# A change to a kernel

A Trainium2 kernel in raw Bass. Each change is traced through the code before it is run; then its result is given, and at the end why.

## The inputs

From the reference program:

~~~python
D_MODEL = 1024
BATCH = 1
SEQ = 256
DEPTH = 1
CHUNK = 64
Q_BLOCK = 128
EPS = 1e-6
CONV_WIDTH = D_MODEL
CONV_K = 3
N_HEADS = D_MODEL // 128
QK_NOPE = 128
QK_ROPE = 64
QK_HEAD = QK_NOPE + QK_ROPE
V_HEAD = D_MODEL // N_HEADS
Q_LORA = (3 * D_MODEL) // 8
KV_LORA = D_MODEL // 4
ROPE_BASE = 10000.0
COL_SIZES = (CONV_WIDTH, CONV_WIDTH, CONV_WIDTH, Q_LORA, KV_LORA, QK_ROPE, D_MODEL, D_MODEL)
D_IN_ALL = sum(COL_SIZES)
COL_SPLITS = tuple(int(v) for v in np.cumsum(COL_SIZES)[:-1])
N_GROUPS = 4
EXPERTS_PER_GROUP = 8
N_EXPERTS = N_GROUPS * EXPERTS_PER_GROUP
TOP_K = 2
D_EXPERT = D_MODEL // 4
kernel_name = 'hybrid_conv_mla_hmoe_block'
_drawn_inputs = setup_inputs
def setup_inputs(seed: int = 0) -> dict:
    key = jax.random.key(seed)
    ks = jax.random.split(key, 24)
    f32 = jnp.float32
    nrm = lambda k, shape, s: jax.random.normal(k, shape, f32) * s
    L = DEPTH
    x = jax.random.normal(ks[0], (BATCH, SEQ, D_MODEL), f32)
    c = jax.random.normal(ks[1], (BATCH, D_MODEL), f32)
    offsets = jax.random.randint(ks[2], (BATCH, 1), 0, 4096, dtype=jnp.int32)
    positions = (offsets + jnp.arange(SEQ, dtype=jnp.int32)[None, :]).astype(jnp.int32)
    return {
        'x': x,
        'c': c,
        'positions': positions,
        'w_ada': nrm(ks[3], (L, D_MODEL, 6 * D_MODEL), D_MODEL ** -0.5),
        'b_ada': nrm(ks[4], (L, 6 * D_MODEL), 0.01),
        'norm1_g': 1.0 + nrm(ks[5], (L, D_MODEL), 0.02),
        'w_in': nrm(ks[6], (L, D_MODEL, D_IN_ALL), D_MODEL ** -0.5),
        'conv_w': nrm(ks[7], (L, CONV_K, CONV_WIDTH), CONV_K ** -0.5),
        'q_a_norm_g': 1.0 + nrm(ks[8], (L, Q_LORA), 0.02),
        'w_q_b': nrm(ks[9], (L, Q_LORA, N_HEADS * QK_HEAD), Q_LORA ** -0.5),
        'kv_a_norm_g': 1.0 + nrm(ks[10], (L, KV_LORA), 0.02),
        'w_kv_b': nrm(ks[11], (L, KV_LORA, N_HEADS * (QK_NOPE + V_HEAD)), KV_LORA ** -0.5),
        'q_norm_g': 1.0 + nrm(ks[12], (L, QK_HEAD), 0.02),
        'k_norm_g': 1.0 + nrm(ks[13], (L, QK_HEAD), 0.02),
        'w_o': nrm(ks[14], (L, D_MODEL, D_MODEL), D_MODEL ** -0.5),
        'norm2_g': 1.0 + nrm(ks[15], (L, D_MODEL), 0.02),
        'w_router_group': nrm(ks[16], (L, D_MODEL, N_GROUPS), D_MODEL ** -0.5),
        'b_router_group': nrm(ks[17], (L, N_GROUPS), 0.01),
        'w_router_expert': nrm(ks[18], (L, D_MODEL, N_EXPERTS), D_MODEL ** -0.5),
        'b_router_expert': nrm(ks[19], (L, N_EXPERTS), 0.01),
        'w_exp_gate': nrm(ks[20], (L, N_GROUPS, EXPERTS_PER_GROUP, D_MODEL, D_EXPERT), D_MODEL ** -0.5),
        'w_exp_up': nrm(ks[21], (L, N_GROUPS, EXPERTS_PER_GROUP, D_MODEL, D_EXPERT), D_MODEL ** -0.5),
        'w_exp_down': nrm(ks[22], (L, N_GROUPS, EXPERTS_PER_GROUP, D_EXPERT, D_MODEL), D_EXPERT ** -0.5),
    }
def setup_inputs(seed=0):
    import zlib
    import numpy as np
    out = dict(_drawn_inputs(seed))
    spreads = {}
    factors = {'q_a_norm_g': 8.0,
     'kv_a_norm_g': 8.0,
     'q_norm_g': 8.0,
     'k_norm_g': 8.0,
     'b_router_group': 24.895,
     'b_router_expert': 19.973,
     'norm2_g': 4.406}
    for name, (base, spread) in spreads.items():
        noise = np.random.default_rng([zlib.crc32(name.encode()), seed]).standard_normal(out[name].shape)
        drawn = base * np.exp(spread * noise) if base else spread * noise
        out[name] = __import__('jax').numpy.asarray(drawn.astype(out[name].dtype))
    for name, factor in factors.items():
        out[name] = (out[name] * factor).astype(out[name].dtype)
    return out
~~~

## The kernel

This version passes the check below. Parts that the changes do not touch are left out, as marked.

~~~python
from contextlib import ExitStack
import concourse.bass as bass
from concourse import mybir
F32 = mybir.dt.float32
I32 = mybir.dt.int32
ACT = mybir.ActivationFunctionType
ALU = mybir.AluOpType
AX_X = mybir.AxisListType.X
PI = 3.14159265358979
P = 128
D = 1024
T = 256
KT = D // P
TT = T // P
HEADS = 8
NOPE, ROPE = 128, 64
QK = NOPE + ROPE
QL, KVL = 384, 256
GROUPS, PER_GROUP = 4, 8
EXPERTS = GROUPS * PER_GROUP
FF = 256
SLOTS = 2 * T
WIN = 32
EPS = 1e-6
LOW = -1.0e30
CHUNK = 64
SMALL_WIDTHS = (("b_ada", 48), ("g1", KT), ("g2", KT), ("c", KT), ("g_qa", 3), ("g_kva", 2),
# ... lines 28 to 34 stand in the diff
        out[name] = (at, width)
        at += width
    return out, at
SMALL, N_SMALL = places(SMALL_WIDTHS)
# ... lines 39 to 48 left out
WO_COLS = KT * 4 * P
GU_COLS = 2 * KT * FF
DOWN_COLS = (FF // P) * D
EX_SLOTS = 7
# ... lines 53 to 58 stand in the diff
            return ctx.enter_context(nc.sbuf_tensor(name, shape, dt))
        def sem(name):
            return ctx.enter_context(nc.semaphore(name))
        ps = ctx.enter_context(nc.psum_tensor("ps", [P, 8, 512], F32))
# ... lines 63 to 66 left out
        xT = sb("xT", [P, KT, T])
        act2 = sb("act2", [P, 2 * KT, T])
        hT = act2[:, 0:KT, :]
        merged = act2[:, KT:2 * KT, :]
        h2_rows = merged.rearrange("p (t a) n -> p t (a n)", t=TT)
        small = sb("small", [P, N_SMALL])
        const = sb("const", [P, N_CONST])
        ones = sb("ones", [P, P])
        eps_q = sb("eps_q", [P, 1])
        eps_1 = sb("eps_1", [P, 1])
        c_rep = sb("c_rep", [P, KT, WIN])
        mod = sb("mod", [P, 48])
        a12 = sb("a12", [P, 2, KT])
# ... lines 80 to 83 left out
        work = sb("work", [P, WORK])
        work_at = [0]
        def piece(cols, parts=P):
            a = work_at[0]
            work_at[0] += cols
            assert work_at[0] <= WORK
            return work[0:parts, a:a + cols]
# ... lines 91 to 113 left out
        stat = piece(16)
        posi, posf = q_x.bitcast(I32), k_r
        work_at[0] = 0
        sel = piece(TT * WIN).rearrange("p (t n) -> p t n", t=TT)
        sel_both = piece(4 * WIN).rearrange("p (c t n) -> p c t n", c=2, t=TT)
        rows_sb = piece(T)
        xw = piece(KT * WIN).rearrange("p (k n) -> p k n", k=KT)
        gu_sb = piece(P)
        silu_t = piece(2 * WIN)
        act_t = piece(2 * WIN)
        ycomb = piece(2 * T)
        y_sb, comb = ycomb[:, 0:T], ycomb[:, T:2 * T]
# ... lines 126 to 141 stand in the diff
            if place < len(ex_place):
                return ex_place[place][:, 2 * FF * k:2 * FF * (k + 1)]
            half, at = (split_head, split_tail)[k // (KT // 2)], k % (KT // 2)
            return half[:, 2 * FF * at:2 * FF * (at + 1)]
        def place_down(place):
            return ex_place[place][:, GU_COLS:] if place < len(ex_place) else split_tail[:, GU_COLS // 2:]
        table = sb("table", [1, EXPERTS + 1], I32)
        ada_beside = wex[:, OWN - 1, 0:ADA_COLS]
        ada_rows = wex[:, OWN - 1, GU_COLS:GU_COLS + P]
        def sm(name, i=0, n=None, parts=P):
            a, w = SMALL[name]
            return small[0:parts, a + i:a + i + (n or w)]
        def co(name, parts=P):
            a, w = CONST[name]
            return const[0:parts, a:a + w]
        ident, before = co("ident"), co("before")
        x_landed, small_landed, const_landed, pos_landed = sem("x_landed"), sem("small_landed"), sem("const_landed"), sem("pos_landed")
        mix_landed = [sem("mix_landed0"), sem("mix_landed1")]
        ada_landed = [sem(f"ada_landed{s}") for s in range(4)]
        ada_done = sem("ada_done")
        ex_landed = [sem(f"ex_landed{s}") for s in range(EX_SLOTS)]
        dve_step = sem("dve_step")
        setup_done = sem("setup_done")
        c_ready, xsq_ready, xss_ready, r1_ready = sem("c_ready"), sem("xsq_ready"), sem("xss_ready"), sem("r1_ready")
        h_ready = sem("h_ready")
        lat_ready, lat_sq_ready, lat_ss_ready, lat_rms_ready = sem("lat_ready"), sem("lat_sq_ready"), sem("lat_ss_ready"), sem("lat_rms_ready")
        angles_ready, trig_ready = sem("angles_ready"), sem("trig_ready")
        krope_ready, kswap_ready, lat_norm_ready = sem("krope_ready"), sem("kswap_ready"), sem("lat_norm_ready")
        krot_ready = sem("krot_ready")
        qk_ready, qr_ready, v_ready = sem("qk_ready"), sem("qr_ready"), sem("v_ready")
        sq_ready, sq_joined, v_copied, qx_ready = sem("sq_ready"), sem("sq_joined"), sem("v_copied"), sem("qx_ready")
        kss_ready, qss_ready, swap_ready = sem("kss_ready"), sem("qss_ready"), sem("swap_ready")
        rk_sqrt, qs_sqrt, kq_ready = sem("rk_sqrt"), sem("qs_sqrt"), sem("kq_ready")
        zxc_ready, zx_copied, u_done = sem("zxc_ready"), sem("zx_copied"), sem("u_done")
        s_ready, max_ready, exp_done, p_ready = sem("s_ready"), sem("max_ready"), sem("exp_done"), sem("p_ready")
        zbg_ready, conv_gate_ready, y_done = sem("zbg_ready"), sem("conv_gate_ready"), sem("y_done")
# ... lines 178 to 186 stand in the diff
        y_cleared = sem("y_cleared")
        ada_copied, ada_turned = sem("ada_copied"), sem("ada_turned")
        mod_ready = sem("mod_ready")
        xw_ready, gu_ready, gu_copied, gu_turned = sem("xw_ready"), sem("gu_ready"), sem("gu_copied"), sem("gu_turned")
        silu_done, act_done, down_ready = sem("silu_done"), sem("act_done"), sem("down_ready")
        sel_pair, sel_ready, comb_half, comb_pair, comb_ready, pool_turn = (sem("sel_pair"), sem("sel_ready"), sem("comb_half"), sem("comb_pair"), sem("comb_ready"), sem("pool_turn"))
# ... lines 193 to 198 stand in the diff
        def windows_before(eng, e):
            return eng.value_load(table[0:1, bass.ds(e, 1)], min_val=0, max_val=WINDOWS)
        @block.sync
        def _(sp):
            sp.dma_start(small[:], small_d).then_inc(small_landed, 16)
            def ada_load(n):
                sp.dma_start(wex[:, n, 0:ADA_COLS], ada_d[n]).then_inc(ada_landed[n], 16)
            def split_load(e, part):
                dst, cols = ((split_head, slice(0, GU_COLS // 2)), (split_tail, slice(GU_COLS // 2, GU_COLS + DOWN_COLS)))[part]
                sp.dma_start(dst, ex_d[e][:, cols]).then_inc(ex_landed[EX_SLOTS - 1], 16)
            def expert_load(s, e):
                if s < len(ex_place):
                    sp.dma_start(ex_place[s], ex_d[e]).then_inc(ex_landed[s], 16)
# ... lines 212 to 214 left out
            def ring(n, src):
                if n == 2:
                    sp.wait_ge(lat_ready, 1)
                elif n > 2:
                    sp.wait_ge(v_ready, n - 2)
                sp.dma_start(ring_slot[n % 2][:, 0:src.shape[1]], src).then_inc(mix_landed[n % 2], 16)
# ... lines 221 to 223 left out
            sp.dma_start(xT[:], xT_d).then_inc(x_landed, 16)
            sp.dma_start(const[:], const_d).then_inc(const_landed, 16)
            sp.dma_start(posi, pos_d).then_inc(pos_landed, 16)
# ... lines 227 to 230 left out
            def beside_load(j):
                sp.wait_ge(ada_done, 4 + j)
                sp.dma_start(ada_beside, ada_d[4 + j]).then_inc(ada_landed[3], 16)
            beside_load(0)
            mix_load(1)
            for c in range(HEADS):
# ... lines 237 to 242 left out
                if c + 1 < HEADS:
                    beside_load(c + 1)
            sp.wait_ge(ada_turned, 1 + HEADS)
            expert_load(OWN - 1, OWN - 1)
            last = EX_SLOTS - 1
            sp.wait_ge(merged_ready, HEADS)
            split_load(last, 1)
# ... lines 250 to 256 stand in the diff
                upto = windows_before(sp, e + 1)
                sp.wait_ge(down_ready, upto)
                expert_load(s, e + EX_SLOTS)
            for e in range(EXPERTS - EX_SLOTS):
                next_expert(e % EX_SLOTS, e)
            for m in range(KT):
                sp.wait_ge(out_done, m + 1)
                sp.dma_start(out_d[m], xT[:, m, :]).then_inc(out_stored, 16)
            sp.wait_ge(out_stored, 16 * KT)
        @block.gpsimd
        def _(pool):
            for h in range(HEADS):
                half = slice(ROPE * (h % 2), ROPE * (h % 2 + 1))
                pool.wait_ge(sq_ready, h + 1)
                nc.gpsimd.tensor_tensor(k_sq[0:ROPE, :], k_sq[0:ROPE, :], k_rope_sq[0:ROPE, :], ALU.add).then_inc(sq_joined, 1)
                nc.gpsimd.tensor_tensor(q_sq[half, :], q_sq[half, :], qr_sq[half, :], ALU.add).then_inc(sq_joined, 1)
# ... lines 273 to 276 left out
            with pool.Fori(0, windows_before(pool, EXPERTS)) as n:
# ... lines 278 to 280 left out
                for c in range(2):
                    rows = slice(c * T, (c + 1) * T)
                    nc.gpsimd.tensor_scalar(comb_both[:, rows], slot_row[:, rows], lane_now, None, ALU.is_equal).then_inc(comb_half, 1)
                pool.wait_ge(comb_half, n * 2 + 2)
                pool.sem_inc(pool_turn, 1)
                nc.gpsimd.tensor_scalar(lane_now, lane_now, float(WIN), None, ALU.add).then_inc(comb_pair, 1)
                nc.gpsimd.tensor_tensor(comb_both, comb_both, weight_row, ALU.mult).then_inc(comb_pair, 1)
                pool.wait_ge(comb_pair, n * 2 + 3)
                pool.wait_ge(combined, n + 1)
                nc.gpsimd.tensor_tensor(comb, comb_both[:, 0:T], comb_both[:, T:2 * T], ALU.add).then_inc(comb_ready, 1)
        @block.scalar
        def _(act):
            act.wait_ge(small_landed, 16)
            nc.scalar.activation(c_rep[:], sm("c").unsqueeze(2).broadcast_to([P, KT, WIN]), ACT.Silu).then_inc(c_ready, 1)
            act.wait_ge(x_landed, 16)
            nc.scalar.activation(merged, xT[:], ACT.Square).then_inc(xsq_ready, 1)
# ... lines 297 to 301 left out
            nc.scalar.activation(rms[:, 0:T], ps[:, 3, 0:T], ACT.Sqrt, bias=eps_1[:], scale=1.0 / D).then_inc(r1_ready, 1)
            act.wait_ge(ada_done, 4)
            nc.scalar.copy(act2[:, 8:10, :].rearrange("p a n -> p (a n)"), ps[:, 0, :]).then_inc(ada_copied, 1)
# ... lines 305 to 308 left out
            nc.scalar.activation(k_rope_sq, ps[:, 4, T:2 * T], ACT.Square).then_inc(lat_sq_ready, 1)
            act.wait_ge(lat_ss_ready, 1)
            nc.scalar.activation(rms[:, 0:T], ps[:, 3, 0:T], ACT.Sqrt, bias=eps_1[:], scale=1.0 / QL)
            nc.scalar.activation(rms[:, T:2 * T], ps[:, 3, T:2 * T], ACT.Sqrt, bias=eps_1[:], scale=1.0 / KVL).then_inc(lat_rms_ready, 1)
            def conv_input(h):
                act.wait_ge(zxc_ready, h + 1)
                nc.scalar.copy(zx, ps[:, 5, 0:T]).then_inc(zx_copied, 1)
            def conv_gate(h):
                act.wait_ge(zbg_ready, h + 1)
                nc.scalar.activation(t_gate, ps[:, 6, T:2 * T], ACT.Tanh, scale=0.5).then_inc(conv_gate_ready, 1)
            conv_input(0)
            conv_gate(0)
            for h in range(HEADS):
# ... lines 322 to 328 left out
                act.wait_ge(zgm_ready, h + 1)
                if h > 0:
                    act.wait_ge(merged_ready, h)
                nc.scalar.activation(m_gate, ps[:, 7, 0:T], ACT.Tanh, scale=0.5).then_inc(mla_gate_ready, 1)
                act.wait_ge(v_ready, h + 1)
                nc.scalar.copy(v_sb, ps[:, 2, 0:2 * P].rearrange("p (a b) -> p a b", a=2)).then_inc(v_copied, 1)
                act.wait_ge(kss_ready, h + 1)
                nc.scalar.activation(rk_s, ps[:, 3, 0:T], ACT.Sqrt, bias=eps_1[:], scale=1.0 / QK).then_inc(rk_sqrt, 1)
                act.wait_ge(qss_ready, h + 1)
                nc.scalar.activation(stat[:, 0:2], ps[:, 4, 0:2], ACT.Sqrt, bias=eps_q[:], scale=1.0).then_inc(qs_sqrt, 1)
                if h + 1 < HEADS:
                    conv_input(h + 1)
                act.wait_ge(max_ready, h + 1)
                nc.scalar.activation(probs[:, 0:P], scores[:, 0:P], ACT.Exp, bias=stat[:, 6:7], scale=stat[:, 2:3], accum_out=stat[:, 8:9])
                nc.scalar.activation(probs[:, P:P + T], scores[:, P:P + T], ACT.Exp, bias=stat[:, 7:8], scale=stat[:, 3:4], accum_out=stat[:, 9:10]).then_inc(exp_done, 1)
                act.wait_ge(ada_done, h + 5)
                nc.scalar.copy(ada_rows, ps[:, 0, 0:P]).then_inc(ada_copied, 1)
                if h + 1 < HEADS:
# ... lines 347 to 366 stand in the diff
            nc.scalar.copy(weight_row, ps[:, 2, :]).then_inc(spread_copied, 1)
            act.wait_ge(spread_ready, 2)
            nc.scalar.copy(slot_row, ps[:, 1, :]).then_inc(spread_copied, 1)
            act.wait_ge(y_cleared, 1)
            act.sem_inc(y_copied, 1)
            act.wait_ge(table_ready, 1)
            with act.Fori(0, windows_before(act, EXPERTS)) as n:
                act.wait_ge(gu_turned, n + 1)
                nc.scalar.activation(silu_t, ps[:, 1, 0:2 * WIN], ACT.Silu).then_inc(silu_done, 1)
                act.wait_ge(combined, n + 1)
                act.wait_ge(down_ready, n + 1)
                nc.scalar.copy(y_sb, ps[:, 2, 0:T]).then_inc(y_copied, 1)
        @block.tensor
        def _(pe):
            def mm(out, lhsT, rhs, start, stop, **kw):
                return nc.tensor.matmul(out, lhsT, rhs, start=start, stop=stop, **kw)
# ... lines 383 to 429 left out
            mm(ps[:, 0, 0:T], co("swap"), k_r, True, True).then_inc(kswap_ready, 1)
# ... lines 431 to 433 left out
            conv_tile(0, 4, ps[:, 7, 0:T]).then_inc(zgm_ready, 1)
            pe.wait_ge(lat_norm_ready, 1)
            pe.wait_ge(krot_ready, 1)
            def attend(h):
                pe.wait_ge(pT_copied, h + 1)
                mm(ps[:, 2, T:2 * T], v_sb[:, 0, :], pT[:, 0:T], True, False)
                mm(ps[:, 2, T + P:2 * T], v_sb[:, 1, :], pT[:, T:T + P], False, True).then_inc(o_ready, 1)
            WO_BANK = (5, 6, 7, 1)
# ... lines 442 to 447 stand in the diff
                    if (m, k) == (0, 0) or (m, k) == (4, 0):
                        n = WO0 + m // 4
                        pe.wait_ge(mix_landed[n % 2], 16 * (n // 2 + 1))
                    if (m, k) == (4, 0):
                        pe.wait_ge(mla_gate_ready, HEADS)
                    project(m, k)
                del early[:count]
            for h in range(HEADS):
# ... lines 456 to 458 left out
                if h > 0:
                    pe.wait_ge(kq_ready, h)
                    pe.wait_ge(mod_ready, h)
                for k in range(3):
                    mm(ps[:, 0, 0:T], wq[:, k, :], q_lat[:, k, :], k == 0, k == 2)
                for k in range(2):
# ... lines 465 to 470 stand in the diff
                    last.then_inc(qr_ready, 1)
                if h > 0:
                    attend(h - 1)
                if h + 1 < HEADS:
# ... lines 475 to 488 left out
                mm(ps[:, 3, 0:T], ones[:], k_sq, True, True).then_inc(kss_ready, 1)
# ... lines 490 to 492 left out
                if h % 2 == 0:
                    pe.wait_ge(qx_ready, h // 2 + 1)
                    mm(ps[:, 1, T:2 * T], co("swap"), q_x, True, True).then_inc(swap_ready, 1)
# ... lines 496 to 505 left out
                mm(ps[:, 3, 0:P], q_r[rope, 0:P], k_r[rope, 0:P], False, True)
                mm(ps[:, 3, P:P + T], q_n[:, P:T], k_n, True, False)
                mm(ps[:, 3, P:P + T], q_r[rope, P:T], k_r[rope, :], False, True).then_inc(s_ready, 1)
                pe.wait_ge(ada_landed[3], 16 * h + 32)
                ada_item(ada_beside, ps[:, 0, 0:P]).then_inc(ada_done, 1)
                if h + 1 < HEADS:
                    conv_tile(h + 1, 3, ps[:, 6, T:2 * T]).then_inc(zbg_ready, 1)
                else:
# ... lines 514 to 519 stand in the diff
                else:
                    project_early(8)
                pe.wait_ge(p_ready, h + 1)
                nc.tensor.transpose(ps[:, 4, 0:P], probs[:, 0:P], ident)
                nc.tensor.transpose(ps[:, 4, P:2 * P], probs[:, P:2 * P], ident)
                nc.tensor.transpose(ps[:, 4, 2 * P:3 * P], probs[:, 2 * P:3 * P], ident).then_inc(pT_ready, 1)
            project_early(8)
            attend(HEADS - 1)
            for m in range(8):
                project(m, HEADS - 2)
            pe.wait_ge(merged_ready, HEADS)
# ... lines 531 to 560 stand in the diff
                        last = mm(ps[:, bank, c * T + t * P:c * T + (t + 1) * P], columns[:, c, t:t + 1].broadcast_to([P, P]), ident, True, True)
                last.then_inc(spread_ready, 1)
# ... lines 563 to 569 stand in the diff
            def gather(n):
                pe.wait_ge(sel_ready, n + 1)
                for t in range(TT):
                    for q in range(4):
                        last = mm(ps[q * WIN:(q + 1) * WIN, 3, 0:T], sel[:, t, :], h2_rows[:, t, q * T:(q + 1) * T], t == 0, t == TT - 1)
                last.then_inc(rows_ready, 1)
            def turn_rows(n):
                pe.wait_ge(rows_copied, n + 1)
                nc.tensor.transpose(ps[:, 0, P:2 * P], rows_sb[:, 0:P], ident)
                nc.tensor.transpose(ps[:, 0, 2 * P:3 * P], rows_sb[:, P:T], ident).then_inc(rows_turned, 1)
            def combine(n):
                pe.wait_ge(y_copied, n + 1)
                pe.wait_ge(comb_ready, n + 1)
                for h in range(2):
                    for q in range(4):
                        last = mm(ps[:, 4 + q, h * T:(h + 1) * T], y_sb[q * WIN:(q + 1) * WIN, h * P:(h + 1) * P], comb[q * WIN:(q + 1) * WIN, :],
                                  False, True, skip_group_check=True)
                last.then_inc(combined, 1)
            def window(place, use, n):
                wdn = place_down(place).rearrange("p (f c) -> p f c", f=2)
                pe.wait_ge(ex_landed[place], use * (16 if place < len(ex_place) else 32))
                pe.wait_ge(xw_ready, n + 1)
# ... lines 592 to 597 left out
                nc.tensor.transpose(ps[:, 1, 0:P], gu_sb, ident).then_inc(gu_turned, 1)
# ... lines 599 to 623 left out
        def _(dve):
# ... lines 625 to 628 left out
            def link(ins):
                chain[0] += 1
                ins.then_inc(dve_step, 1)
                dve.wait_ge(dve_step, step_value(chain[0]))
            v.memset(ones[:], 1.0).then_inc(setup_done, 1)
            v.memset(eps_1[:], EPS).then_inc(setup_done, 1)
            v.memset(eps_q[:], EPS * QK).then_inc(setup_done, 1)
            v.memset(u, 0.0).then_inc(setup_done, 1)
# ... lines 637 to 643 stand in the diff
            link(v.tensor_scalar(posf, posf, co("inv_freq"), None, ALU.mult))
            for out, quarter in ((sin_t, 0.0), (cos_t, 0.25)):
                link(v.tensor_scalar(out, posf, 1.0 / (2 * PI), quarter, ALU.mult, ALU.add))
                link(v.tensor_scalar(out, out, MAGIC, None, ALU.add))
                link(v.tensor_scalar(out, out, MAGIC, None, ALU.subtract))
                link(v.scalar_tensor_tensor(rope_t, out, -C1, posf, ALU.mult, ALU.add))
                link(v.scalar_tensor_tensor(rope_t, out, -C2, rope_t, ALU.mult, ALU.add))
                link(v.scalar_tensor_tensor(rope_t, out, -C3, rope_t, ALU.mult, ALU.add))
# ... lines 652 to 665 left out
            for k in range(KT):
                v.tensor_scalar(hT[:, k, :], hT[:, k, :], a12[:, 0, k:k + 1], mod[:, k:k + 1], ALU.mult, ALU.add).then_inc(h_ready, 1)
            dve.wait_ge(lat_sq_ready, 1)
            v.tensor_scalar(k_r, ps[:, 4, T:2 * T], sm("gk_rope"), None, ALU.mult).then_inc(krope_ready, 1)
# ... lines 670 to 674 left out
            v.tensor_tensor(k_rot, k_rot, rope_t, ALU.add).then_inc(krot_ready, 1)
# ... lines 676 to 682 left out
            v.tensor_tensor(stat[:, 15:16], sm("gq_nope"), sm("gk_nope"), ALU.mult).then_inc(lat_norm_ready, 1)
# ... lines 684 to 691 left out
            def conv_gated(h):
                dve.wait_ge(conv_gate_ready, h + 1)
                link(v.scalar_tensor_tensor(conv_t, ps[:, 6, 0:T], 0.5, conv_t, ALU.mult, ALU.mult))
                v.scalar_tensor_tensor(merged[:, h, :], t_gate, 1.0, conv_t, ALU.add, ALU.mult).then_inc(y_done, 1)
            def merge(h):
# ... lines 697 to 700 left out
                v.scalar_tensor_tensor(merged[:, h, :], o_t, 0.5, merged[:, h, :], ALU.mult, ALU.add).then_inc(merged_ready, 1)
            conv_taps(0)
            conv_gated(0)
            for h in range(HEADS):
# ... lines 705 to 708 left out
                if h % 2 == 0:
                    v.tensor_scalar(q_x, ps[:, 1, 0:T], sm("gq_rope"), None, ALU.mult).then_inc(qx_ready, 1)
# ... lines 711 to 713 left out
                if h % 2 == 0:
# ... lines 715 to 718 left out
                    link(v.tensor_tensor(q_r, q_r, rope_t, ALU.add))
                dve.wait_ge(rk_sqrt, h + 1)
                link(v.reciprocal(rk, rk_s))
                link(v.tensor_tensor(k_n, rk, ps[:, 0, T:2 * T], ALU.mult))
# ... lines 723 to 728 stand in the diff
                mask = co("mask")
                v.tensor_tensor_reduce(out=scores[:, 0:P], in0=ps[:, 3, 0:P], in1=mask[:, P:T], scale=1.0, scalar=2 * LOW,
                                       op0=ALU.add, op1=ALU.max, accum_out=stat[:, 4:5])
                link(v.tensor_tensor_reduce(out=scores[:, P:P + T], in0=ps[:, 3, P:P + T], in1=mask, scale=1.0, scalar=2 * LOW,
                                            op0=ALU.add, op1=ALU.max, accum_out=stat[:, 5:6]))
                v.scalar_tensor_tensor(stat[:, 6:8], stat[:, 4:6], -1.0, stat[:, 2:4], ALU.mult, ALU.mult).then_inc(max_ready, 1)
                dve.wait_ge(exp_done, h + 1)
                link(v.reciprocal(stat[:, 10:12], stat[:, 8:10]))
                link(v.tensor_scalar(probs[:, 0:P], probs[:, 0:P], stat[:, 10:11], None, ALU.mult))
                v.tensor_scalar(probs[:, P:P + T], probs[:, P:P + T], stat[:, 11:12], None, ALU.mult).then_inc(p_ready, 1)
# ... lines 739 to 812 stand in the diff
            def select(n):
                v.tensor_tensor(sel_both, slot_now.unsqueeze(1).unsqueeze(1).broadcast_to([P, 2, TT, WIN]), slot_tok.unsqueeze(3).broadcast_to([P, 2, TT, WIN]),
                                ALU.is_equal).then_inc(sel_pair, 1)
                dve.wait_ge(sel_pair, n * 2 + 1)
# ... lines 817 to 833 stand in the diff
                dve.wait_ge(rows_ready, n + 2)
                v.tensor_copy(rows_sb, ps[:, 3, 0:T]).then_inc(rows_copied, 1)
# ... lines 836 to 842 stand in the diff
            for m in range(KT):
                v.scalar_tensor_tensor(xT[:, m, :], ps[:, 4 + m // 2, (m % 2) * T:(m % 2 + 1) * T], mod[:, 40 + m:41 + m], xT[:, m, :], ALU.mult, ALU.add).then_inc(out_done, 1)
def constants():
    import numpy as np
    c = np.zeros((P, N_CONST), np.float32)
    def put(name, a):
        at, w = CONST[name]
        c[0:a.shape[0], at:at + w] = a
# ... lines 851 to 858 left out
    put("swap", np.kron(np.eye(2, dtype=np.float32), swap))
    put("lane_no", (r % WIN).astype(np.float32)[:, None])
    put("slot_no", np.broadcast_to(np.arange(WIN, dtype=np.float32), (P, WIN)))
    mask = np.zeros((P, T), np.float32)
# ... lines 863 to 869 stand in the diff
    return c
def kernel(**inputs):
    import numpy as np
    import concourse.bacc as bacc
    from concourse.bass_utils import run_bass_kernel_spmd as run
    a = {k: np.asarray(v) for k, v in inputs.items()}
# ... lines 876 to 881 left out
    small = np.zeros((P, N_SMALL), np.float32)
    def put(name, x):
        at, w = SMALL[name]
        small[0:x.shape[0], at:at + w] = x
# ... lines 886 to 893 left out
    put("gq_rope", np.tile(a["q_norm_g"][0, NOPE:, None], (2, 1)))
    put("gk_rope", np.tile(a["k_norm_g"][0, NOPE:, None], (2, 1)))
# ... lines 896 to 910 left out
        mix.append(np.concatenate(parts, axis=1))
# ... lines 912 to 938 left out
~~~

## The check

Each version is built for the chip and then run in the instruction-level simulator with its race detector on. The run must end, and the outputs must be finite and agree with the reference within bounds. A version can fail by a data race, a semaphore race, a deadlock, NaN or inf, wrong values, a read of memory that it has not written, or a refusal by the build. The simulator fills memory that was never written with NaN and refuses most reads of bytes that still belong to an earlier tile.

## Change 1, to the kernel above

~~~diff
--- before.py
+++ after.py
@@ -28,7 +28,7 @@
                 ("gq_nope", 1), ("gk_nope", 1), ("gq_rope", 1), ("gk_rope", 1), ("conv", 3 * KT),
                 ("b_router", 36), ("w_router", KT * 36))
 CONST_WIDTHS = (("ident", P), ("before", P), ("swap", P), ("slot_no", WIN), ("lane_no", 1), ("mask", T),
-                ("group_no", GROUPS), ("expert_no", PER_GROUP), ("inv_freq", 1), ("row_no", 1))
+                ("group_no", GROUPS), ("expert_no", EXPERTS), ("less_magic", EXPERTS), ("inv_freq", 1), ("row_no", 1))
 def places(widths):
     at, out = 0, {}
     for name, width in widths:
@@ -53,6 +53,7 @@
 OWN = 4
 WINDOWS = EXPERTS + SLOTS // WIN
 WORK = 7040
+MAGIC = 1.5 * 2.0 ** 23
 def block_kernel(nc, xT_d, pos_d, small_d, const_d, ada_d, lat_d, mix_even_d, mix_odd_d, wo_d, ex_d, out_d):
     with ExitStack() as ctx:
         def sb(name, shape, dt=F32):
@@ -126,16 +127,18 @@
         comb_both = piece(2 * T)
         slot_now = piece(WIN)
         lane_now = piece(1)
-        wins = piece(3 * EXPERTS)
+        wins = piece(2 * EXPERTS + 1)
         lg = piece(72).rearrange("p (t n) -> p t n", t=TT)
-        r2s, r2 = comb_both[:, 0:T], comb_both[:, T:2 * T]
-        g_work = piece(5 * 8).rearrange("p (a t n) -> p a t n", a=5, t=TT)
-        e_work = piece(6 * 16).rearrange("p (a t n) -> p a t n", a=6, t=TT)
+        g_work = piece(4 * 8).rearrange("p (a t n) -> p a t n", a=4, t=TT)
+        e_work = piece(2 * 64).rearrange("p (a t n) -> p a t n", a=2, t=TT)
         s_work = piece(24).rearrange("p (a t) -> p a t", a=12)
-        oh = piece(4 * 64).rearrange("p (a t n) -> p a t n", a=4, t=TT)
+        oh = piece(3 * 64).rearrange("p (a t n) -> p a t n", a=3, t=TT)
         slots = piece(64).rearrange("p (t n) -> p t n", t=TT)
         slot_oh = piece(128).rearrange("p (c t n) -> p c t n", c=2, t=TT)
         slot_tok = piece(4).rearrange("p (c t) -> p c t", c=2)
+        turn_by = hT[:, 0:KT // 2, :].rearrange("p a n -> p (a n)").rearrange("p (k c) -> p k c", k=KT)
+        x2_sq = [hT[:, 4:6, :], hT[:, 6:8, :], comb_both.rearrange("p (k n) -> p k n", k=2), work[:, TT * WIN + 4 * WIN:TT * WIN + 4 * WIN + 2 * T].rearrange("p (k n) -> p k n", k=2)]
+        rs_tok, r_tok = s_work[:, 10, :], s_work[:, 11, :]
         split_tail = piece(GU_COLS // 2 + DOWN_COLS)
         split_head = act2[:, 0:KT, :].rearrange("p a n -> p (a n)")
         def place_gu(place, k):
@@ -178,9 +181,9 @@
         pT_ready, pT_copied = sem("pT_ready"), sem("pT_copied")
         zgm_ready, mla_gate_ready = sem("zgm_ready"), sem("mla_gate_ready")
         o_ready, merged_ready = sem("o_ready"), sem("merged_ready")
-        wo_ready, x2_ready, x2sq_ready, x2ss_ready, r2_ready, h2_ready = (sem("wo_ready"), sem("x2_ready"), sem("x2sq_ready"), sem("x2ss_ready"), sem("r2_ready"), sem("h2_ready"))
-        h2_scaled = sem("h2_scaled")
-        lg_ready, h2r_ready, h2r_copied = sem("lg_ready"), sem("h2r_ready"), sem("h2r_copied")
+        wo_ready, x2_ready, x2sq_ready, x2ss_ready, rs_ready, r2_ready = (sem("wo_ready"), sem("x2_ready"), sem("x2sq_ready"), sem("x2ss_ready"), sem("rs_ready"), sem("r2_ready"))
+        part_ready, bias_ready, router_ready = sem("part_ready"), sem("bias_ready"), sem("router_ready")
+        h2r_ready, h2r_copied = sem("h2r_ready"), sem("h2r_copied")
         gdiff_ready, gexp_ready, ediff_ready, eexp_ready = sem("gdiff_ready"), sem("gexp_ready"), sem("ediff_ready"), sem("eexp_ready")
         onehot_ready, rank_ready, table_ready = sem("onehot_ready"), sem("rank_ready"), sem("table_ready")
         w_tok_ready, slot_tok_ready, spread_ready, spread_copied = sem("w_tok_ready"), sem("slot_tok_ready"), sem("spread_ready"), sem("spread_copied")
@@ -193,6 +196,7 @@
         rows_ready, rows_copied, rows_turned = sem("rows_ready"), sem("rows_copied"), sem("rows_turned")
         y_copied, combined = sem("y_copied"), sem("combined")
         out_done, out_stored = sem("out_done"), sem("out_stored")
+        ROW_BANK = ((0, 2), (3, 4))
         MIX0 = 1
         WO0 = MIX0 + HEADS
         block = ctx.enter_context(nc.Block())
@@ -250,7 +254,8 @@
             for n in range(2):
                 sp.wait_ge(wo_ready, 2 * n + 2)
                 expert_load(OWN + n, OWN + n)
-            sp.wait_ge(h2r_ready, 4)
+            sp.wait_ge(h2r_ready, 2)
+            sp.wait_ge(x2ss_ready, 1)
             split_load(last, 0)
             sp.wait_ge(table_ready, 1)
             def next_expert(s, e):
@@ -347,20 +352,20 @@
                     conv_gate(h + 1)
                 act.wait_ge(pT_ready, h + 1)
                 nc.scalar.copy(pT, ps[:, 4, 0:P + T]).then_inc(pT_copied, 1)
+            act.wait_ge(p_ready, HEADS)
+            nc.scalar.activation(rs_tok[:, 0:1], eps_1[:], ACT.Sqrt)
             for a in range(4):
                 act.wait_ge(x2_ready, a + 1)
-                nc.scalar.activation(hT[:, 2 * a:2 * a + 2, :], xT[:, 2 * a:2 * a + 2, :], ACT.Square).then_inc(x2sq_ready, 1)
+                nc.scalar.activation(x2_sq[a], xT[:, 2 * a:2 * a + 2, :], ACT.Square).then_inc(x2sq_ready, 1)
             act.wait_ge(x2ss_ready, 1)
-            nc.scalar.activation(r2s, ps[:, 3, 0:T], ACT.Sqrt, bias=eps_1[:], scale=1.0 / D).then_inc(r2_ready, 1)
-            for k in range(KT):
-                act.wait_ge(h2_scaled, k + 1)
-                nc.scalar.activation(hT[:, k, :], hT[:, k, :], ACT.Identity, bias=mod[:, 24 + k:25 + k]).then_inc(h2_ready, 1)
-            for b in range(4):
-                act.wait_ge(h2r_ready, b + 1)
-                nc.scalar.copy(h2_rows[:, b // 2, (b % 2) * 512:(b % 2) * 512 + 512], ps[:, 1 + b, :]).then_inc(h2r_copied, 1)
-                if b == 1:
-                    act.wait_ge(gdiff_ready, 1)
-                    nc.scalar.activation(g_work[:, 1], g_work[:, 1], ACT.Exp).then_inc(gexp_ready, 1)
+            nc.scalar.activation(rs_tok, ps[:, 5, 128:130], ACT.Sqrt, bias=eps_1[:], scale=1.0 / D).then_inc(rs_ready, 1)
+            act.wait_ge(r2_ready, 1)
+            for t in range(TT):
+                for b in range(2):
+                    act.wait_ge(h2r_ready, 1 + b)
+                    nc.scalar.mul(h2_rows[:, t, b * 512:b * 512 + 512], ps[:, ROW_BANK[b][t], :], r_tok[:, t:t + 1]).then_inc(h2r_copied, 1)
+            act.wait_ge(gdiff_ready, 1)
+            nc.scalar.activation(g_work[:, 1], g_work[:, 1], ACT.Exp).then_inc(gexp_ready, 1)
             act.wait_ge(ediff_ready, 1)
             nc.scalar.activation(s_work[:, 6, :], s_work[:, 5, :], ACT.Exp).then_inc(eexp_ready, 1)
             act.wait_ge(spread_ready, 1)
@@ -442,6 +447,7 @@
             wo = [ring_slot[(WO0 + a) % 2][:, 0:WO_COLS].rearrange("p (m k c) -> p m k c", m=4, k=KT) for a in range(2)]
             def project(m, k):
                 return mm(ps[:, WO_BANK[m // 2], (m % 2) * T:(m % 2 + 1) * T], wo[m // 4][:, m % 4, k, :], merged[:, k, :], k == 0 and m % 2 == 0, k == KT - 1, skip_group_check=True)
+            a0 = SMALL["w_router"][0]
             early = [(m, k) for m in range(8) for k in range(HEADS - 2)]
             def project_early(count):
                 for m, k in early[:count]:
@@ -465,6 +471,8 @@
                     last = mm(ps[:, 0, T:2 * T], wkv[:, k, 0:NOPE], kv_lat[:, k, :], k == 0, k == 1)
                 last.then_inc(qk_ready, 1)
                 if h % 2 == 0:
+                    if h == 6:
+                        pe.wait_ge(bias_ready, 1)
                     wqr = slot[:, WQR_AT:MIX_COLS[0]].rearrange("p (k c) -> p k c", k=3)
                     for k in range(3):
                         last = mm(ps[:, 1, 0:T], wqr[:, k, :], q_lat[:, k, :], k == 0, k == 2)
@@ -514,6 +522,10 @@
                     project_early(8)
                 pe.wait_ge(ada_copied, h + 2)
                 nc.tensor.transpose(ps[:, 0, P:2 * P], ada_rows, ident).then_inc(ada_turned, 1)
+                if h == 5:
+                    for k in range(KT):
+                        last = mm(ps[:, 1, 0:36], mod[:, 24 + k:25 + k].broadcast_to([P, P]), small[:, a0 + 36 * k:a0 + 36 * k + 36], k == 0, k == KT - 1)
+                    last.then_inc(part_ready, 1)
                 if h + 1 < HEADS:
                     pe.wait_ge(mla_gate_ready, h + 1)
                     conv_tile(h + 1, 4, ps[:, 7, 0:T]).then_inc(zgm_ready, 1)
@@ -531,30 +543,29 @@
             for a in range(4):
                 project(2 * a, HEADS - 1)
                 project(2 * a + 1, HEADS - 1).then_inc(wo_ready, 1)
-            for k in range(KT):
-                if k % 2 == 0:
-                    pe.wait_ge(x2sq_ready, k // 2 + 1)
-                last = mm(ps[:, 3, 0:T], ones[:], hT[:, k, :], k == 0, k == KT - 1)
+            pe.wait_ge(router_ready, 2)
+            for a in range(4):
+                pe.wait_ge(x2_ready, a + 1)
+                for k in range(2 * a, 2 * a + 2):
+                    for t in range(TT):
+                        mm(ps[:, 5, 64 * t:64 * t + 36], xT[:, k, t * P:(t + 1) * P], small[:, a0 + 36 * k:a0 + 36 * k + 36], k == 0 and t == 0, k == KT - 1, skip_group_check=True)
+                for k in range(2 * a, 2 * a + 2):
+                    for t in range(TT):
+                        last = mm(ps[:, ROW_BANK[a // 2][t], (k % 4) * P:(k % 4 + 1) * P], xT[:, k, t * P:(t + 1) * P], turn_by[:, k, :], k % 4 == 0, True, skip_group_check=True)
+                if a % 2 == 1:
+                    last.then_inc(h2r_ready, 1)
+                pe.wait_ge(x2sq_ready, a + 1)
+                for k in range(2):
+                    for t in range(TT):
+                        last = mm(ps[:, 5, 128 + t:129 + t], x2_sq[a][:, k, t * P:(t + 1) * P], ones[:, 0:1], False, a == 3 and k == 1, skip_group_check=True)
             last.then_inc(x2ss_ready, 1)
-            pe.wait_ge(h2_ready, KT)
-            a0 = SMALL["w_router"][0]
-            for t in range(TT):
-                for k in range(KT):
-                    last = mm(ps[:, 6, 64 * t:64 * t + 36], hT[:, k, t * P:(t + 1) * P], small[:, a0 + 36 * k:a0 + 36 * k + 36], k == 0, k == KT - 1)
-            last.then_inc(lg_ready, 1)
-            for b in range(4):
-                for q in range(4):
-                    last = nc.tensor.transpose(ps[:, 1 + b, q * P:(q + 1) * P], hT[:, (b % 2) * 4 + q, (b // 2) * P:(b // 2 + 1) * P], ident)
-                last.then_inc(h2r_ready, 1)
             pe.wait_ge(y_cleared, 1)
-            for b in (1, 3):
+            for b in (2, 3):
                 mm(ps[:, 4 + b, :], ones[:], ycomb, True, True)
             pe.wait_ge(onehot_ready, 1)
-            mm(ps[:, 0, 0:32], before, oh[:, 2, 0, :], True, True)
-            mm(ps[:, 0, 32:64], ones[:], oh[:, 2, 0, :], True, False)
-            mm(ps[:, 0, 32:64], before, oh[:, 2, 1, :], False, True)
-            mm(ps[:, 0, 64:96], ones[:], oh[:, 2, 0, :], True, False)
-            mm(ps[:, 0, 64:96], ones[:], oh[:, 2, 1, :], False, True).then_inc(rank_ready, 1)
+            mm(ps[:, 1, 0:64], before, oh[:, 2].rearrange("p t n -> p (t n)"), True, False, skip_group_check=True)
+            mm(ps[:, 1, 32:96].rearrange("p (a n) -> p a n", a=2), ones[:], oh[:, 2, 0, :].unsqueeze(1).broadcast_to([P, 2, EXPERTS]), False, False, skip_group_check=True)
+            mm(ps[:, 1, 64:96], ones[:], oh[:, 2, 1, :], False, True, skip_group_check=True).then_inc(rank_ready, 1)
             def spread(bank, columns):
                 for c in range(2):
                     for t in range(TT):
@@ -563,7 +574,7 @@
             pe.wait_ge(h2r_copied, 4)
             pe.wait_ge(w_tok_ready, 1)
             spread(2, s_work[:, 8:10, :])
-            for b in (0, 2):
+            for b in (0, 1):
                 mm(ps[:, 4 + b, :], ones[:], ycomb, True, True)
             pe.wait_ge(slot_tok_ready, 1)
             spread(1, slot_tok)
@@ -637,7 +648,6 @@
             C1 = 6.28125
             C2 = 0.0019350051879882812
             C3 = 2 * 3.141592653589793 - C1 - C2
-            MAGIC = 1.5 * 2.0 ** 23
             dve.wait_ge(pos_landed, 16)
             dve.wait_ge(const_landed, 16)
             link(v.tensor_copy(posf, posi))
@@ -723,6 +733,13 @@
                 v.tensor_tensor(k_r[rope, :], k_rot[rope, :], rk[rope, :], ALU.mult).then_inc(kq_ready, 1)
                 if h + 1 < HEADS:
                     conv_taps(h + 1)
+                else:
+                    dve.wait_ge(mod_ready, 6)
+                    dve.wait_ge(zgm_ready, HEADS)
+                    link(v.scalar_tensor_tensor(a12[:, 1, :], mod[:, 32:40], 1.0, sm("g2"), ALU.add, ALU.mult))
+                    w_router = sm("w_router").rearrange("p (k n) -> p k n", k=KT)
+                    v.tensor_tensor(w_router, w_router, a12[:, 1, :].unsqueeze(2).broadcast_to([P, KT, 36]), ALU.mult).then_inc(router_ready, 1)
+                    v.tensor_tensor(turn_by, ident.unsqueeze(1).broadcast_to([P, KT, P]), a12[:, 1, :].unsqueeze(2).broadcast_to([P, KT, P]), ALU.mult).then_inc(router_ready, 1)
                 dve.wait_ge(qs_sqrt, h + 1)
                 v.reciprocal(stat[:, 2:4], stat[:, 0:2])
                 dve.wait_ge(s_ready, h + 1)
@@ -739,74 +756,71 @@
                 dve.wait_ge(ada_turned, h + 2)
                 v.tensor_tensor(mod[:, 4 * h + 16:4 * h + 20], ps[:, 0, P:2 * P].rearrange("p (a c) -> p a c", c=WIN)[:, :, 0:1].rearrange("p a c -> p (a c)"),
                                 sm("b_ada", 4 * h + 16, 4), ALU.add).then_inc(mod_ready, 1)
+                if h == 5:
+                    dve.wait_ge(part_ready, 1)
+                    v.tensor_tensor(sm("b_router"), sm("b_router"), ps[:, 1, 0:36], ALU.add).then_inc(bias_ready, 1)
                 if h + 1 < HEADS:
                     conv_gated(h + 1)
             merge(HEADS - 1)
             v.memset(ycomb, 0.0).then_inc(y_cleared, 1)
+            v.memset(wins[:, 0:1], 0.0)
             dve.wait_ge(mod_ready, HEADS)
-            link(v.scalar_tensor_tensor(a12[:, 1, :], mod[:, 32:40], 1.0, sm("g2"), ALU.add, ALU.mult))
             for a, bank in enumerate((5, 6, 7, 1)):
                 dve.wait_ge(wo_ready, a + 1)
                 for m in range(2 * a, 2 * a + 2):
                     last = v.scalar_tensor_tensor(xT[:, m, :], ps[:, bank, (m % 2) * T:(m % 2 + 1) * T], mod[:, 16 + m:17 + m], xT[:, m, :], ALU.mult, ALU.add)
                 last.then_inc(x2_ready, 1)
-            dve.wait_ge(x2_ready, 4)
+            dve.wait_ge(rs_ready, 1)
+            v.reciprocal(r_tok, rs_tok).then_inc(r2_ready, 1)
             dve.wait_ge(r2_ready, 1)
-            link(v.reciprocal(r2, r2s))
-            for k in range(KT):
-                v.scalar_tensor_tensor(hT[:, k, :], xT[:, k, :], a12[:, 1, k:k + 1], r2, ALU.mult, ALU.mult).then_inc(h2_scaled, 1)
-            dve.wait_ge(lg_ready, 1)
-            logits_ps = ps[:, 6, 0:128].rearrange("p (t n) -> p t n", t=TT)[:, :, 0:36]
-            link(v.tensor_tensor(lg, logits_ps, sm("b_router").unsqueeze(1).broadcast_to([P, TT, 36]), ALU.add))
-            G = [P, TT, GROUPS]
-            E = [P, TT, PER_GROUP]
-            G4 = [P, GROUPS, PER_GROUP]
-            def b(ap, shape):
-                return ap.unsqueeze(2).broadcast_to(shape)
-            def first_of_max(values, number, top, tmp, onehot, shape, idx):
+            dve.wait_ge(bias_ready, 1)
+            for t in range(TT):
+                last = v.scalar_tensor_tensor(lg[:, t, :], ps[:, 5, 64 * t:64 * t + 36], r_tok[:, t:t + 1], sm("b_router"), ALU.mult, ALU.add)
+            link(last)
+            lg_g, lg_e = lg[:, :, 0:GROUPS], lg[:, :, GROUPS:]
+            top, first, d_top, e_top = s_work[:, 0, :], s_work[:, 1, :], s_work[:, 5, :], s_work[:, 6, :]
+            g_eq, g_no = g_work[:, 0], co("group_no")
+            masked, e_no = e_work[:, 0], co("expert_no")
+            e_eq = e_work[:, 1]
+            def first_of_max(values, top, eq, number, first):
                 link(v.tensor_reduce(top, values, AX_X, ALU.max))
-                link(v.tensor_tensor(tmp, values, b(top, shape), ALU.is_equal))
-                link(v.tensor_tensor(tmp, tmp, number, ALU.mult))
-                link(v.tensor_reduce(idx, tmp, AX_X, ALU.min))
-                link(v.tensor_tensor(onehot, number, b(idx, shape), ALU.is_equal))
-            g_no = co("group_no").unsqueeze(1).broadcast_to(G)
-            e_no = co("expert_no").unsqueeze(1).broadcast_to(E)
-            lg_g = lg[:, :, 0:GROUPS]
-            first_of_max(lg_g, g_no, s_work[:, 0, :], g_work[:, 0], g_work[:, 2], G, s_work[:, 1, :])
-            v.tensor_tensor(g_work[:, 1], lg_g, b(s_work[:, 0, :], G), ALU.subtract).then_inc(gdiff_ready, 1)
+                for t in range(TT):
+                    last = v.scalar_tensor_tensor(eq[:, t, :], values[:, t, :], top[:, t:t + 1], number, ALU.is_equal, ALU.mult)
+                link(last)
+                link(v.tensor_reduce(first, eq, AX_X, ALU.min))
+            first_of_max(lg_g, top, g_eq, g_no, first)
             for t in range(TT):
-                link(v.tensor_tensor(oh[:, 3, t, :].rearrange("p (g e) -> p g e", g=GROUPS),
-                                     lg[:, t, GROUPS:].rearrange("p (g e) -> p g e", g=GROUPS),
-                                     g_work[:, 2, t, :].unsqueeze(2).broadcast_to(G4), ALU.mult))
-                link(v.tensor_reduce(e_work[:, 0, t, :], oh[:, 3, t, :].rearrange("p (g e) -> p e g", g=GROUPS), AX_X, ALU.add))
-            first_of_max(e_work[:, 0], e_no, s_work[:, 2, :], e_work[:, 1], e_work[:, 2], E, s_work[:, 3, :])
-            link(v.scalar_tensor_tensor(e_work[:, 3].rearrange("p t n -> p (t n)"), e_work[:, 2].rearrange("p t n -> p (t n)"), LOW,
-                                        e_work[:, 0].rearrange("p t n -> p (t n)"), ALU.mult, ALU.add))
-            first_of_max(e_work[:, 3], e_no, s_work[:, 4, :], e_work[:, 1], e_work[:, 4], E, s_work[:, 3, :])
-            v.tensor_tensor(s_work[:, 5, :], s_work[:, 4, :], s_work[:, 2, :], ALU.subtract).then_inc(ediff_ready, 1)
-            for c, e in ((0, 2), (1, 4)):
+                last = v.tensor_scalar(g_work[:, 2, t, :], g_no, first[:, t:t + 1], LOW, ALU.not_equal, ALU.mult)
+            v.tensor_tensor(g_work[:, 1], lg_g, top.unsqueeze(2).broadcast_to([P, TT, GROUPS]), ALU.subtract).then_inc(gdiff_ready, 1)
+            link(last)
+            for t in range(TT):
+                last = v.tensor_tensor(masked[:, t, :].rearrange("p (g e) -> p g e", g=GROUPS), lg_e[:, t, :].rearrange("p (g e) -> p g e", g=GROUPS),
+                                       g_work[:, 2, t, :].unsqueeze(2).broadcast_to([P, GROUPS, PER_GROUP]), ALU.add)
+            link(last)
+            for c in range(2):
+                first_of_max(masked, s_work[:, 2 + c, :], e_eq, e_no, first)
                 for t in range(TT):
-                    link(v.tensor_tensor(oh[:, c, t, :].rearrange("p (g e) -> p g e", g=GROUPS),
-                                         g_work[:, 2, t, :].unsqueeze(2).broadcast_to(G4),
-                                         e_work[:, e, t, :].unsqueeze(1).broadcast_to(G4), ALU.mult))
+                    last = v.tensor_scalar(oh[:, c, t, :], e_no, first[:, t:t + 1], None, ALU.is_equal)
+                link(last)
+                if c == 0:
+                    link(v.scalar_tensor_tensor(masked, oh[:, 0], LOW, masked, ALU.mult, ALU.add))
             v.tensor_tensor(oh[:, 2], oh[:, 0], oh[:, 1], ALU.add).then_inc(onehot_ready, 1)
+            v.tensor_tensor(d_top, s_work[:, 3, :], s_work[:, 2, :], ALU.subtract).then_inc(ediff_ready, 1)
             dve.wait_ge(gexp_ready, 1)
             link(v.tensor_reduce(s_work[:, 7, :], g_work[:, 1], AX_X, ALU.add))
             dve.wait_ge(eexp_ready, 1)
-            link(v.scalar_tensor_tensor(s_work[:, 8, :], s_work[:, 6, :], 1.0, s_work[:, 7, :], ALU.add, ALU.mult))
+            link(v.scalar_tensor_tensor(s_work[:, 8, :], e_top, 1.0, s_work[:, 7, :], ALU.add, ALU.mult))
             link(v.reciprocal(s_work[:, 8, :], s_work[:, 8, :]))
-            v.tensor_tensor(s_work[:, 9, :], s_work[:, 8, :], s_work[:, 6, :], ALU.mult).then_inc(w_tok_ready, 1)
+            v.tensor_tensor(s_work[:, 9, :], s_work[:, 8, :], e_top, ALU.mult).then_inc(w_tok_ready, 1)
             v.tensor_copy(slot_now, co("slot_no"))
             link(v.tensor_copy(lane_now, co("lane_no")))
             dve.wait_ge(rank_ready, 1)
             E1 = EXPERTS
-            windows, upto_e, first_slot = wins[:, 0:E1], wins[:, E1:2 * E1], wins[:, 2 * E1:3 * E1]
-            link(v.tensor_scalar(windows, ps[:, 0, 64:96], 1.0, 1.0 / WIN, ALU.max, ALU.mult))
+            windows, upto_e = wins[:, E1 + 1:2 * E1 + 1], wins[:, 0:E1 + 1]
+            link(v.tensor_scalar(windows, ps[:, 1, 64:96], 1.0, 1.0 / WIN, ALU.max, ALU.mult))
             link(v.tensor_scalar(windows, windows, 0.5 - 0.5 / WIN, MAGIC, ALU.add, ALU.add))
-            link(v.tensor_scalar(windows, windows, MAGIC, None, ALU.subtract))
-            link(v.tensor_tensor_scan(upto_e, ones[:, 0:E1], windows, 0.0, ALU.mult, ALU.add))
-            link(v.tensor_tensor(first_slot, upto_e, windows, ALU.subtract))
-            link(v.scalar_tensor_tensor(slots, first_slot.unsqueeze(1).broadcast_to([P, TT, E1]), float(WIN), ps[:, 0, 0:64].rearrange("p (t n) -> p t n", t=TT), ALU.mult, ALU.add))
+            link(v.tensor_tensor_scan(upto_e[:, 1:E1 + 1], co("less_magic"), windows, 0.0, ALU.add, ALU.add))
+            link(v.scalar_tensor_tensor(slots, upto_e[:, 0:E1].unsqueeze(1).broadcast_to([P, TT, E1]), float(WIN), ps[:, 1, 0:64].rearrange("p (t n) -> p t n", t=TT), ALU.mult, ALU.add))
             link(v.tensor_tensor(slot_oh, oh[:, 0:2], slots.unsqueeze(1).broadcast_to([P, 2, TT, E1]), ALU.mult))
             link(v.tensor_reduce(slot_tok, slot_oh, AX_X, ALU.add))
             dve.sem_inc(slot_tok_ready, 1)
@@ -817,17 +831,17 @@
                 v.tensor_tensor(sel, sel_both[:, 0], sel_both[:, 1], ALU.add).then_inc(sel_ready, 1)
                 v.tensor_scalar(slot_now, slot_now, float(WIN), None, ALU.add).then_inc(sel_pair, 1)
             select(0)
-            v.memset(table[0:1, 0:1], 0.0)
-            link(v.tensor_copy(table[0:1, 1:E1 + 1], upto_e[0:1, :]))
+            link(v.tensor_copy(table[0:1, :], upto_e[0:1, :]))
             dve.sem_inc(table_ready, 1)
             dve.wait_ge(sel_pair, 2)
             xw_ps = ps[:, 0, P:3 * P].rearrange("p (h q n) -> p q h n", h=2, q=4)
+            shift2 = mod[:, 24:32].rearrange("p (q h) -> p q h", h=2).unsqueeze(3).broadcast_to([P, 4, 2, WIN])
             xw_v = xw.rearrange("p (q h) n -> p q h n", h=2)
             dve.wait_ge(rows_ready, 1)
             v.tensor_copy(rows_sb, ps[:, 3, 0:T]).then_inc(rows_copied, 1)
             select(1)
             dve.wait_ge(rows_turned, 1)
-            v.tensor_copy(xw_v, xw_ps).then_inc(xw_ready, 1)
+            v.tensor_tensor(xw_v, xw_ps, shift2, ALU.add).then_inc(xw_ready, 1)
             with dve.Fori(0, windows_before(dve, EXPERTS)) as n:
                 dve.wait_ge(gu_ready, n + 1)
                 v.tensor_copy(gu_sb, ps[:, 0, 0:P]).then_inc(gu_copied, 1)
@@ -836,7 +850,7 @@
                 dve.wait_ge(silu_done, n + 1)
                 v.tensor_tensor(act_t, silu_t, ps[:, 1, 2 * WIN:4 * WIN], ALU.mult).then_inc(act_done, 1)
                 dve.wait_ge(rows_turned, n + 2)
-                v.tensor_copy(xw_v, xw_ps).then_inc(xw_ready, 1)
+                v.tensor_tensor(xw_v, xw_ps, shift2, ALU.add).then_inc(xw_ready, 1)
                 dve.wait_ge(sel_pair, n * 2 + 4)
                 select(n + 2)
             dve.wait_ge(combined, windows_before(dve, EXPERTS) + 1)
@@ -863,7 +877,8 @@
     mask[0:CHUNK, T - CHUNK:] = LOW
     put("mask", mask)
     put("group_no", np.broadcast_to(np.arange(GROUPS, dtype=np.float32) - 100, (P, GROUPS)))
-    put("expert_no", np.broadcast_to(np.arange(PER_GROUP, dtype=np.float32) - 100, (P, PER_GROUP)))
+    put("expert_no", np.broadcast_to(np.arange(EXPERTS, dtype=np.float32) - 100, (P, EXPERTS)))
+    put("less_magic", np.full((P, EXPERTS), -MAGIC, np.float32))
     put("row_no", np.arange(P, dtype=np.float32)[:, None])
     inv = np.float32(10000.0) ** (-np.arange(0, ROPE, 2, dtype=np.float32) / np.float32(ROPE))
     put("inv_freq", np.concatenate([inv, inv, inv, inv]).astype(np.float32)[:, None])
~~~

### Trace

1. Hunks in order.
- Constants: `expert_no` 8→32 columns, new `less_magic` 32, `MAGIC` moves to module level.
- Work pieces: `wins` 65, `g_work` 32, `e_work` 128, `oh` 192; new views `turn_by` (hT 0:4), `x2_sq` (hT 4:8, `comb_both`, work 192:704), `rs_tok`, `r_tok`.
- Semaphores: `h2_ready`, `h2_scaled`, `lg_ready` go; `rs_ready`, `part_ready`, `bias_ready`, `router_ready` come. `ROW_BANK` is banks 0,2,3,4.
- SP: `split_load(last, 0)` waits `h2r_ready` 2 and `x2ss_ready` 1.
- ACT: early Sqrt, squares into `x2_sq`, per-token scale, row copies, Exp moved later.
- PE: shift·router into bank 1 at h=5, bias wait at h=6, router/rows/sum of squares in banks 5,0,2,3,4, merged rank in bank 1, zeroing order.
- DVE: router scaling at h=7, bias update at h=5, new top-2, scan, table and shift at `xw`.

2. Work layout. Up to `comb_both` the pieces take 64+128+256+256+128+64+64+512 = 1472 columns. So `comb_both` is 1472–1984, `wins` 2017–2082, `s_work` 2314–2338, `split_tail` 2726–6822. That is below 7040. The index 192 in `x2_sq[3]` covers `rows_sb` and `xw` exactly (192–704), clear of `ycomb` at 960. The const tile grows 56 columns, 224 bytes; the SBUF total cannot be formed.

3. Does the part product use finished values? At h=5 PE has passed `pe.wait_ge(mod_ready, h)`, so heads 0..4 wrote mod 16..35; it reads 24..31. Router weights are still unscaled there. `start` at k=0 clears bank 1. Its former contents are the rope product and swap of head 4; DVE consumed both before `kq_ready` 5, waited at the start of head 5. ACT's possible square of that bank is in lines left out, but `sq_ready`/`sq_joined` of head 4 precede its `kss`. Next bank-1 write is `wqr` at h=6, after `pe.wait_ge(bias_ready, 1)`.

4. Can that wait deadlock? PE at h=5 issues `ada_turned`, part, then waits `p_ready`. DVE at h=5 increments `p_ready` first, then waits `ada_turned` 7 and `part_ready` 1, then increments `bias_ready`. Nothing of head 6 is needed for it. No cycle.

5. Router scaling at h=7. DVE waits `mod_ready` 6, so mod 32..39 (heads 4,5) are there. `zgm_ready` 8 comes from `conv_tile(7, 4)`, issued at the end of head 6, the last printed reader of hT; PE matmuls complete in order. Then `turn_by` may overwrite hT 0:4 (1024 = 8×128 columns). `w_router` is overwritten after DVE itself waited `part_ready` at h=5, so the WAR against PE is closed. PE's first read waits `router_ready` 2.

6. PE loop. a=0: `x2_ready` 1 frees bank 5. Router t=0 starts and clears bank 5; t=1 (64..99) and sums (128,129) find clear bits and overwrite. The Trainium skill's PSUM page gives that idiom: `first_mm` only on the first matmul in the bank, others on disjoint columns. Middle, a=2: k=4 starts banks 3 and 4. Last, a=3: the second `h2r_ready` and `x2ss_ready`. Old readers of banks 0 and 2 (mod update, merge) precede `x2_ready` on DVE; score reads of bank 3 too; bank 4's ACT copy was awaited by `attend`. DVE meanwhile reads banks 6, 7, 1, which are distinct.

7. Squares. ACT writes hT 4:8, `comb_both`, work 192:704 after `x2_ready`, itself after `merge(HEADS - 1)`, so attention reads of those columns are done. SP overwrites hT only after both `h2r_ready` 2 and `x2ss_ready`, covering `turn_by` and the squares.

8. Is the early `nc.scalar.activation(rs_tok[:, 0:1], eps_1[:], ACT.Sqrt)` safe? It writes work column 2334 after `p_ready` 8 and after ACT's last pT copy, but before `attend(7)` and `merge(7)` must finish. Which attention piece lies there is in lines left out. If it were `pT`, `v_sb` or `m_gate` this would race; the printed lines do not decide it. It stays as the open risk.

9. Row math. Each row product is x·a12 per token, and ACT scales by `r_tok`. h2_rows overlays `merged`, whose last PE reads precede `wo_ready` 4. The shift enters at `xw`: transposed columns h,q correspond to k=2q+h, and `shift2` splits mod 24+k the same way. Only one PSUM input; the four-dimensional shape matches that of `sel_both`. Empty slots now hold the shift rather than zero, but `comb` gives them weight zero.

10. Router algebra: (x·(w·a12))·r + b + shift·w equals the old logits. `first_of_max`: equal entries carry −100+i, others 0, so the minimum is the first maximum. Other groups get −1e30, the first pick also −1e30; seven finite candidates remain. `link(last)` waits for the t=1 instruction; t=0 was earlier on the strict FIFO engine. `gdiff` between them does not disturb it.

11. Rank. First matmul: both tiles' prefix in 0:64, clearing the bank. Second: columns 32:64 accumulate tile 0's total, 64:96 overwrite. Third adds tile 1. DVE's bank-1 reads for m=6,7 precede `x2_ready` 4. The unstopped columns 0:64 are under `skip_group_check`; `attend` leaves a similar half without a stop even without that flag, though acceptance of it stays open.

12. Scan: windows holds w+12582912. (−MAGIC + s) + (MAGIC + w) is exact, since integers of that size below 2^24 fit fp32. Column 0 was set by `v.memset(wins[:, 0:1], 0.0)` long before; linked DVE steps lie between. Table copies 33 entries: 0 then cumulative, as before.

13. Tail banks. Zeroing 6,7 follows `x2_ready` 4; `spread(2)` and zeroing 4,5 follow `h2r_copied` 4, and bank 5's logit reads precede `onehot_ready`. `spread(1)` follows `slot_tok_ready`, after the linked rank reads. Turned rows in bank 0 come after ACT's copies.

14. ACT order: row copies need PE and `r2_ready`; `gdiff_ready` comes from DVE, which needs only `rs_ready` and earlier. DVE waits `gexp_ready` after `onehot_ready`. No cycle. `nc.scalar.mul` takes a [P,1] operand; the activation accepts such a scale.

15. Weighing: no fault is established. The riskiest new access with a printed closing line is `turn_by` over hT, closed by `dve.wait_ge(zgm_ready, HEADS)`. What remains open is column 2334 in step 8 (a race if it fails), then a near-tie routing flip. The forecast is a pass.

Verdict before the run: it passes the check (chance of passing: 81 in 100).

### Result

The version passed the check. It also gave the right result on a Trainium2 chip.

## Why change 1 passed

A near version failed with a data race:

~~~text
RaceCondition: Single-core race (core 0)
WRITE(work) without proper synchronization with prior op WRITE(work) which is Activation instruction #113, but this WRITE is only synchronized with Activation instructions through #112. The current op is SDMA packets on HWDGE queue of SP (qSPDynamicHW) engines 0,1,2,3,4,5,6,7,8,9,10,11,12,13,14,15 (#31 on engine 0).
Prior Instruction I-688 : ACT Activation wait:S[p_ready]>=8 out=[dt.float32@work_set+6798:[[7040, 128], [1, 1]]] in=[dt.float32@eps_1_set:[[1, 128], [1, 1]], 0, 1, 0] func=ActivationFunctionType.Sqrt 
[cut]
~~~

From that version to this one:

~~~diff
--- before.py
+++ after.py
@@ -354,5 +354,5 @@
                 nc.scalar.copy(pT, ps[:, 4, 0:P + T]).then_inc(pT_copied, 1)
             act.wait_ge(p_ready, HEADS)
-            nc.scalar.activation(stat[:, 12:13], eps_1[:], ACT.Sqrt)
+            nc.scalar.activation(rs_tok[:, 0:1], eps_1[:], ACT.Sqrt)
             for a in range(4):
                 act.wait_ge(x2_ready, a + 1)
~~~

The easiest place to break is the added dummy Sqrt, which runs after `act.wait_ge(p_ready, HEADS)` while SP may already fill `split_tail`. SP starts `split_load(last, 1)` after `sp.wait_ge(merged_ready, HEADS)`. That wait covers ACT only up to earlier work, since the merge does not depend on the dummy Sqrt; the message says so: synchronized "through #112", the Sqrt being #113.

The pieces before `split_tail` end at column 2726, and its 2048 + 2048 columns run to 6822. The near version wrote `stat[:, 12:13]`, column 6798 in the message, inside that range; ACT and the DMA then write the same bytes unordered. The printed message names the DMA by its queue, engines and a number, not by a line of code; that it is this `split_load` is likely.

The passing line writes `rs_tok[:, 0:1]`, which is `s_work[:, 10, :]` at column 2334, below 2726, so this DMA cannot meet it. The real result reaches `rs_tok` later from the same engine, and DVE reads it after `rs_ready`. The attention pieces at column 2334 are in left-out lines; the simulator's race detector reported none. The deciding rule, that unordered writes to the same bytes race, comes from the message; the addresses come from the code. The near version on a chip: not run.

The trace in hindsight. The forecast was right. Step 8 singled out the right instruction but left it open, asking only about attention pieces; it never compared column 2334 with the DMA into `split_tail`, though step 2 had placed that tile at 2726–6822, which closes this DMA. What attention keeps at 2334 rested on left-out lines; the pass shows no race there in the simulator. Step 3's possible ACT square and step 11's acceptance of unstopped columns were also open; the build and run accepted both.

One false step: step 9, "the four-dimensional shape matches that of `sel_both`". `xw_v` is [P, 4, 2, WIN] and `sel_both` is [P, 2, 2, WIN]; the number of dimensions agrees, not the shape.

To carry over. When a scratch write is added to an engine whose later work a DMA's wait does not cover, compute its column and compare it with every tile that DMA fills over the same work buffer.
